# A change to a kernel

A Trainium2 kernel in raw Bass. Each change is traced through the code before it is run; then its result is given, and at the end why.

## The inputs

From the reference program:

~~~python
D_MODEL = 1024
BATCH = 1
SEQ = 512
DEPTH = 2
CHUNK = 64
N_META = 16
Q_BLOCK = 128
HEAD_DIM = 64
DIFF_WIDTH = D_MODEL // 2
FOX_WIDTH = D_MODEL - DIFF_WIDTH
DIFF_HEADS = DIFF_WIDTH // (2 * HEAD_DIM)
FOX_HEADS = FOX_WIDTH // HEAD_DIM
ROT_DIM = HEAD_DIM // 4
ROPE_THETA = 500000.0
RMS_EPS = 1e-6
SUBLN_EPS = 1e-5
COL_SIZES = (DIFF_WIDTH, DIFF_WIDTH, DIFF_WIDTH, DIFF_WIDTH,
             FOX_WIDTH, FOX_WIDTH, FOX_WIDTH, FOX_HEADS, FOX_WIDTH)
D_IN = 4 * DIFF_WIDTH + 4 * FOX_WIDTH + FOX_HEADS
DEPTH_2 = 1
MEM_LEN = 256
NSA_HEADS = 8
NSA_KV_HEADS = 2
NSA_GROUP = NSA_HEADS // NSA_KV_HEADS
SB_HEADS = 8
MIX_WIDTH = (NSA_HEADS + SB_HEADS) * HEAD_DIM
CMP_LEN = 32
CMP_STRIDE = 16
CMP_HIDDEN = 256
SEL_BLOCK = 64
SEL_TOPK = 16
WINDOW = 512
ROT_DIM_2 = HEAD_DIM // 4
MEM_HEADS = 4
D_FF = 2816
NORM_EPS = 1e-6
NEG = -1e30
FORCE_SCORE = 1e4
KV_W = NSA_KV_HEADS * HEAD_DIM
IN_COLS = sum(IN_SPLITS)
_drawn_inputs = setup_inputs
def setup_inputs(seed=0):
    out = dict(first_inputs(seed))
    for name, value in second_inputs(seed + 1).items():
        if name != "x":
            out[name + "_2"] = value
    return out
def setup_inputs(seed=0):
    import zlib
    import numpy as np
    out = dict(_drawn_inputs(seed))
    spreads = {}
    factors = {'forget_bias': 3.593,
     'subln_gain': 5.716,
     'nsa_q_norm_2': 8.0,
     'nsa_kc_norm_2': 8.0,
     'nsa_ks_norm_2': 8.0,
     'nsa_kw_norm_2': 8.0,
     'cmp_pos_k_2': 8.0,
     'cmp_pos_v_2': 3.254,
     'mem_x_norm_2': 8.0,
     'mem_kv_norm_2': 8.0,
     'mem_q_norm_2': 8.0,
     'mem_k_norm_2': 8.0,
     'ffn2_norm_2': 3.24}
    for name, (base, spread) in spreads.items():
        noise = np.random.default_rng([zlib.crc32(name.encode()), seed]).standard_normal(out[name].shape)
        drawn = base * np.exp(spread * noise) if base else spread * noise
        out[name] = __import__('jax').numpy.asarray(drawn.astype(out[name].dtype))
    for name, factor in factors.items():
        out[name] = (out[name] * factor).astype(out[name].dtype)
    return out
~~~

## The kernel

This version passes the check below. Parts that the changes do not touch are left out, as marked.

~~~python
import math
from contextlib import ExitStack
import numpy as np
import concourse.bass as bass
from concourse import mybir
F32 = mybir.dt.float32
F32R = mybir.dt.float32r
I32 = mybir.dt.int32
ALU = mybir.AluOpType
ACT = mybir.ActivationFunctionType
AX = mybir.AxisListType
D = 1024
T = 512
M = 16
L = M + T
# ... lines 16 to 90 left out
        self.sem, self.n, self.at = sem, 0, Values()
# ... lines 92 to 110 left out
        self.e, self.seen = e, {}
    def wait_ge(self, sem, value):
        if value > self.seen.get(sem, 0):
            self.e.wait_ge(sem, value)
            self.seen[sem] = value
def program(nc, wstream, wpairs, xT, memT, pos, const, param, out):
# ... lines 117 to 120 left out
    with ctx:
# ... lines 122 to 129 left out
        w_hi, x_hi, sq, a_out = signal("w_hi"), signal("x_hi"), signal("sq"), signal("a_out")
        prob, a_flip, a_end, a_one = signal("prob"), signal("a_flip"), signal("a_end"), signal("a_one")
        acc, x_norm, v_lo, v_out, roped = signal("acc"), signal("x_norm"), signal("v_lo"), signal("v_out"), signal("roped")
        peak, v_flip, mixed, v_end, v_one = signal("peak"), signal("v_flip"), signal("mixed"), signal("v_end"), signal("v_one")
        w_lo, x_lo, p_meta, p_one = signal("w_lo"), signal("x_lo"), signal("p_meta"), signal("p_one")
# ... lines 135 to 163 left out
        xb = sb("xb", [128, 2, L])
# ... lines 165 to 167 left out
        scratch = sb("scratch", [128, 4, L])
        rst = sb("rst", [128, L])
        tmpn = sb("tmpn", [128, 2, L])
# ... lines 171 to 181 left out
        one = ExitStack()
# ... lines 183 to 202 left out
        two = ExitStack()
# ... lines 204 to 234 left out
        KM = sb("KM", [128, 4, 256], F32R, at=mem)
        KML = sb("KML", [128, 4, 256], F32R, at=mem)
        VM = sb("VM", [128, 2, 256], at=mem)
        QM = sb("QM", [128, 4, T], F32R, at=mem)
# ... lines 239 to 271 left out
        for i, (key, _, whole) in enumerate(CHUNKS):
# ... lines 273 to 360 left out
        def split_lo(e, on, p):
# ... lines 362 to 366 left out
            e.tensor_tensor(wl[p % 2][:, 0:n], raw[c % 2][:, 0:n], wh[p % 2][:, 0:n].bitcast(F32),
                            ALU.subtract).then_inc(*w_lo(p))
# ... lines 369 to 372 left out
        def split_lo_dve(e, on, p):
            c = CHUNK[PARTS[p]]
            on.wait_ge(*w_hi[p])
            e.tensor_tensor(wl[p % 2][:, 0:1024], raw[c % 2][:, 0:1024], wh[p % 2][:, 0:1024].bitcast(F32),
                            ALU.subtract).then_inc(*s_lo(*PARTS[p]))
# ... lines 378 to 381 left out
        def early_tile(e, on, key, o, n, x_hi_of, x_lo_of, src, between=None):
# ... lines 383 to 387 left out
            for j, (w, t, ready) in enumerate(((hh, th, x_hi_of), (ll, th, x_hi_of), (hh, tl, x_lo_of))):
                if w is ll:
                    on.wait_ge(*w_lo[p])
                for k in range(KT):
                    on.wait_ge(*ready(k))
# ... lines 393 to 398 left out
        def feature_tile(e, on, key, o, n, c0, x, src=None, nk=KT, col=None, last=True):
# ... lines 400 to 432 left out
        def norm_pe(e, on, st, n, halves, k0, a0, extra=None):
# ... lines 434 to 448 left out
        def gained_hi(e, on, st, k, src, gain, dh, *ready):
            for s in ready:
                on.wait_ge(*s)
            e.activation(dh, src, ACT.Copy, scale=gain).then_inc(*x_hi(st, k))
        def gained_lo(e, on, st, k, src, gain, dh, dl):
            on.wait_ge(*x_hi[st, k])
            e.scalar_tensor_tensor(dl, src, gain, dh.bitcast(F32), ALU.mult, ALU.subtract).then_inc(*v_lo(st, k))
        def turned_scale_pe(e, on, st, firsts, r, of=(0, 2, 4, 6)):
# ... lines 457 to 467 left out
        def pair(key, of=(0, 2, 4, 6)):
# ... lines 469 to 479 left out
        def square(e, on, st, k, src, ready, free):
# ... lines 481 to 483 left out
            e.activation(scratch[:, k % 2 if k else summed_at(st), 0:n], src, ACT.Square).then_inc(*sq(st, k))
        def slot_free(st, k, first):
            return first[k] if k < 3 else [acc[st, k - 2]]
        def add_square(e, on, st, k, n):
            if k:
# ... lines 489 to 492 left out
                e.tensor_tensor(total, total, scratch[:, k % 2, 0:n], ALU.add).then_inc(*acc(st, k))
# ... lines 494 to 504 left out
        def swap_rows(e, on, key):
            i, n, made = swap_source(key)
            on.wait_ge(*made)
            if i >= 2:
                on.wait_ge(*roped[SWAPS[i - 2] + ("sin",)])
            else:
                on.wait_ge(*p_one["swap clear"])
            for b in (0, 64):
                for to, of in ((b, b + 8), (b + 8, b)):
                    e.dma_start(xs[to:to + 8, i % 2, 0:n], xb[of:of + 8, i % 2, 0:n]).then_inc(d_swap[i % 2], 16)
        def rope_dve(e, on, key):
# ... lines 516 to 529 left out
            else:
                on.wait_ge(*p_one["clear", l, 0])
# ... lines 532 to 535 left out
        def meta_sum(e, on, v, l, ncols):
            ps, s = token_out(v, l, 0, ncols), tmpn[0:16, 0, 0:ncols]
            on.wait_ge(*token_done(v, l, 0, 5))
            e.tensor_copy(s, ps[32:48]).then_inc(*v_one("meta low", v, l))
# ... lines 540 to 543 left out
        def token_pe(e, on, v, l, ncols, x, firsts, until, src=None, of=tuple(range(8))):
# ... lines 545 to 630 left out
        def last_values_act(e, on, l):
            for i in (1, 3):
                on.wait_ge(*token_done("vb0", l, i, 5))
                on.wait_ge(*v_one["rt", "n%d" % l])
                e.activation(VB[:, i, 0:256], token_out("vb0", l, i, 256), ACT.Copy, scale=rT[:, i:i + 1]).then_inc(
                    *a_out("vb0", l, i))
        def last_values_dve(e, on, l):
            for i in (0, 2, 4):
                n = 128 if i else 16
                on.wait_ge(*p_one["clear"])
# ... lines 641 to 644 left out
        def proj_act(e, on, l):
# ... lines 646 to 659 left out
            for c in range(2):
                v = "va%d" % c
                split_hi(e, on, PART[v, l, 0] + 2)
                for i in (1, 3):
                    on.wait_ge(*token_done(v, l, i, 5))
                    on.wait_ge(*v_one["rt", st])
                    e.activation(VA[:, i, 256 * c:256 * c + 256], token_out(v, l, i, 256), ACT.Copy,
                                 scale=rT[:, i:i + 1]).then_inc(*a_out(v, l, i))
# ... lines 668 to 675 left out
            for c in range(8):
# ... lines 677 to 680 left out
                e.activation(G[:, c, c0:c0 + n], G[:, c, c0:c0 + n], ACT.Silu).then_inc(*a_out(*key))
                if c == 0:
                    on.wait_ge(*v_one["scan", l])
                    e.activation(NCh[0:8, :], Pb1[0:8, 1, :], ACT.Copy).then_inc(*a_one("nch", l))
            e.preload_act_table_set(LN_EXP)
        def proj_dve(e, on, l):
# ... lines 687 to 689 left out
            for j, (kind, c) in enumerate(FEATS):
# ... lines 691 to 705 left out
                elif kind == "fq":
                    on.wait_ge(*p_one["clear", l, 1])
# ... lines 708 to 715 left out
                if j == 3:
                    turned_scale_dve(e, on, st, 5, rT)
                    on.wait_ge(*x_hi[st, KT - 1])
                    on.wait_ge(*v_lo[st, KT - 1])
                    on.wait_ge(*p_one["meta rows"])
# ... lines 721 to 724 left out
            for c in range(2):
                v = "va%d" % c
                for i in (0, 2, 4):
                    n = 16 if i == 0 else 128
                    on.wait_ge(*p_one["clear"])
# ... lines 730 to 733 left out
            for i in range(5):
# ... lines 735 to 737 left out
                on.wait_ge(*p_one["clear"])
# ... lines 739 to 745 left out
            e.scalar_tensor_tensor(b_, z_, 0.0, a_, ALU.min, ALU.subtract).then_inc(*v_one("forget", l))
# ... lines 747 to 759 left out
            e.tensor_tensor_scan(ncm, onesr, PS[0:8, 512 * b + 112:512 * b + 640], 0.0, ALU.mult,
                                 ALU.subtract).then_inc(*v_one("scan", l))
            gate(1)
            on.wait_ge(*a_one["nch", l])
            e.tensor_tensor(NCh[32:40, :], ncm, NCh[0:8, :].bitcast(F32), ALU.subtract).then_inc(*v_one("ncl", l))
# ... lines 765 to 775 left out
        def lambda_dve(e, on):
            for l in range(2):
                b = 8 * l
                on.wait_ge(*a_one["lam", l])
                e.tensor_tensor(small[:, b + 4:b + 5], small[:, b + 3:b + 4], small[:, b + 2:b + 3],
                                ALU.subtract).then_inc(*v_one("lam", l, 2))
# ... lines 782 to 786 left out
        def proj_pool(e, on, l):
            st = "n%d" % l
            if l:
                on.wait_ge(*tile["wout", 0, 7])
                for q, Q in enumerate(Q_of[l]):
                    e.memset(Q[:, :, :], 0.0).then_inc(*p_one("clear", l, q))
# ... lines 793 to 887 left out
        def attention_pe(e, on, plan):
# ... lines 889 to 891 left out
            for s in range(plan.steps):
# ... lines 893 to 903 left out
                for u in plan.flips.get(s - 1, []):
# ... lines 905 to 907 left out
                    if u not in range(len(units)):
                        on.wait_ge(*p_one["meta values", plan.layer])
                    on.wait_ge(*plan.copied(u))
                    if u == plan.jobs[0] and plan.layer is not None:
                        on.wait_ge(*v_out["vb0", plan.layer, 4])
                        on.wait_ge(*a_out["vb0", plan.layer, 3])
# ... lines 914 to 922 left out
        def attention_act(e, on, plan):
            units, name = plan.units, plan.name
            for s in range(plan.steps):
# ... lines 926 to 941 left out
                for u in plan.flips.get(s, []):
                    if not plan.on_dve[u]:
# ... lines 944 to 947 left out
                        e.activation(plan.PT[i % 2][:, 0:n], PS[:, lo:lo + n], ACT.Copy).then_inc(*a_flip(name, u))
                for key, k in plan.ends.get(s, []):
                    end_act(e, on, plan, key, k)
        def attention_dve(e, on, plan):
# ... lines 952 to 961 left out
            for s in range(plan.steps):
# ... lines 963 to 977 left out
                if 0 <= u < len(units) and units[u].pair:
                    q0, q, n = units[u - 1].total[0], units[u].total[0], units[u].n
                    p0, p1 = plan.slot(u - 1)[:, 0:n], plan.slot(u)[:, 0:n]
# ... lines 981 to 987 left out
                    e.scalar_tensor_tensor(p0, p1, q, p0, ALU.mult, ALU.add).then_inc(*mixed(name, u))
                for key, k in plan.ends.get(s, []):
                    end_dve(e, on, plan, key, k)
        def meta_values_pool(e, on, l):
# ... lines 992 to 998 left out
            e.memset(PM["diff"], 0.0).then_inc(*p_one("meta clear", l))
            on.wait_ge(*p_one["meta clear", l])
# ... lines 1001 to 1011 left out
            w.then_inc(*p_one("meta values", l))
            on.wait_ge(*p_one["meta values", l])
# ... lines 1014 to 1075 left out
        def end_act(e, on, plan, key, k):
# ... lines 1077 to 1099 left out
            elif (key[0], k) in (("diff", 5), ("fox", 2), ("mem", 2), ("nsa1", 5)):
# ... lines 1101 to 1108 left out
                e.activation(dh[:, t0:t0 + ntile, c0:c0 + nq], ending(f, ntile, nq), ACT.Copy).then_inc(*x_hi("ao", *key))
# ... lines 1110 to 1195 left out
        def end_low(e, on, key, signal_):
# ... lines 1197 to 1202 left out
            e.tensor_tensor(dl[:, t0:t0 + ntile, c0:c0 + nq], ending(f, ntile, nq),
                            dh[:, t0:t0 + ntile, c0:c0 + nq].bitcast(F32), ALU.subtract).then_inc(*signal_("ao", *key))
# ... lines 1205 to 1238 left out
        def meta_dve(e, on, key, k):
# ... lines 1240 to 1245 left out
            if k == 1:
# ... lines 1247 to 1251 left out
                e.tensor_tensor(P3, three(ps, 8), mx.unsqueeze(2).to_broadcast([16, 8, 16]), ALU.subtract).then_inc(
# ... lines 1253 to 1276 left out
        def layer_plan(l):
# ... lines 1278 to 1289 left out
            for kind, i, m in [(kind, i, m + q) for kind, i, m in pairs for q in range(2)]:
# ... lines 1291 to 1310 left out
                units.append(Unit(
                    terms=terms, n=n, o0=112, banks=banks_of(u, wide, range(3 if beside_meta else 4)),
                    ready=[(v_one, ("ncl", l))], total=(rs[:, 2 * fox + i % 2, m:m + 1], was), group=key,
# ... lines 1314 to 1326 left out
        def residual_pe(e, on, name, x, n, c0, put, src=None):
# ... lines 1328 to 1332 left out
        def layer_ao(l, i=3):
            def ready(k):
# ... lines 1335 to 1357 left out
        def wout_act(e, on, l):
            n, c0 = shape(l, "out")
            st = "n1" if l == 0 else "fin"
            for c in range(KT):
# ... lines 1362 to 1366 left out
                if l:
                    dst = xb[:, c % 2, 0:T] if c else scratch[:, 3, 0:T]
                    if c > 2:
                        on.wait_ge(*acc["gain", c - 2])
                    e.activation(dst, src, ACT.Square, scale=P_("g_final", c, c + 1)).then_inc(*sq("gain", c))
        def wout_dve(e, on, l):
            n, c0 = shape(l, "out")
            st = "n1" if l == 0 else "fin"
            for c in range(KT):
# ... lines 1376 to 1378 left out
                dst = three(h[:, c, c0:c0 + n], halves)
                e.tensor_tensor(dst, dst, out_of(key, n), ALU.add).then_inc(*v_out(*key))
# ... lines 1381 to 1383 left out
                if l and c:
# ... lines 1385 to 1387 left out
                    e.tensor_tensor(scratch[:, 3, 0:T], scratch[:, 3, 0:T], xb[:, c % 2, 0:T], ALU.add).then_inc(
                        *acc("gain", c))
        def parts_pool(e, on, first, last):
            for q in range(PART[first], PART[last] + 1):
                split_lo(e, on, q + 2)
        r2 = scratch[:, 2, 0:T]
        def final_pe(e, on):
# ... lines 1395 to 1397 left out
            e.matmul(ps, C("mean"), scratch[:, 3, 0:T], start=True, stop=True).then_inc(*one_mm("gain"))
# ... lines 1399 to 1431 left out
        def mixed_high(e, on, st, i):
            on.wait_ge(*x_norm[(st,) + MADE[i]])
            e.activation(mixed_rows(XSh, i), MIXED[i], ACT.Copy).then_inc(*x_hi(st, "x", i))
        def mixed_dve(e, on, st):
            r, _ = token_scale(st)
            def low(i):
                on.wait_ge(*x_norm[(st,) + MADE[i]])
                on.wait_ge(*x_hi[st, "x", i])
                e.tensor_tensor(mixed_rows(XSl, i), MIXED[i], mixed_rows(XSh, i).bitcast(F32), ALU.subtract).then_inc(
# ... lines 1441 to 1446 left out
            def turn_(i):
                if i == 1:
                    on.wait_ge(*x_norm[st, "n", 3])
                    n = e.tensor_tensor(t1_, B11, B12, ALU.subtract)
                elif i == 3:
                    on.wait_ge(*x_norm[st, "n", 7])
                    on.wait_ge(*x_norm[st, "t", 1])
                    n = e.scalar_tensor_tensor(t2_, t1_, -1.0, B22, ALU.mult, ALU.subtract)
                elif i == 4:
                    on.wait_ge(*x_norm[st, "t", 3])
                    on.wait_ge(*v_lo[st, "x", 1])
                    on.wait_ge(*x_hi[st, "x", 1])
                    n = e.tensor_tensor(t1_, B22, B12, ALU.subtract)
                else:
                    on.wait_ge(*x_norm[st, "t", 4])
                    n = e.scalar_tensor_tensor(B12, t2_, -1.0, B21, ALU.mult, ALU.subtract)
                n.then_inc(*x_norm(st, "t", i))
# ... lines 1464 to 1473 left out
        def pair_high(e, on, st, q):
# ... lines 1475 to 1479 left out
            e.activation(pair_wh[half_at(st, q)][:, 0:1024], src[:, 0:1024], ACT.Copy).then_inc(*s_hi(st, u, i))
        def pair_low(e, on, st, q):
# ... lines 1482 to 1485 left out
            e.tensor_tensor(pair_wl[s][:, 0:1024], src[:, 0:1024], pair_wh[s][:, 0:1024].bitcast(F32),
                            ALU.subtract).then_inc(*s_lo(st, u, i))
        def pair_sum(e, on, st, u, name):
            of = {role: pair_raw[s][:, 0:1024] for role, s in HOME[u].items()}
            if name == "a":
# ... lines 1491 to 1494 left out
                dst, x, y = of["a"], of["21"], of["22"]
            elif name == "c":
                on.wait_ge(*pair_loaded(st, u, "11"))
                on.wait_ge(*w_sum[st, "a", u])
                dst, x, y = of["21"], of["21"], of["11"]
            elif name == "b":
# ... lines 1501 to 1503 left out
                dst, x, y = of["11"], of["11"], of["a"]
            else:
# ... lines 1506 to 1508 left out
                dst, x, y = of["12"], of["12"], of["11"]
            e.tensor_tensor(dst, x, y, ALU.add).then_inc(*w_sum(st, name, u))
        def pairs_pe(e, on, st):
            for q in range(7 * PAIRS):
# ... lines 1513 to 1516 left out
                on.wait_ge(*v_lo[st, "x", i])
# ... lines 1518 to 1526 left out
        def pair_gates(e, on, st, u):
# ... lines 1528 to 1533 left out
            e.activation(three(gates_, 4), three(ends, 4)[:, :, 0:256], ACT.Silu).then_inc(*a_out(st, "pair", u))
        def pairs_act(e, on, st):
            n = 7 * PAIRS
            for q in range(n):
                u, i = q // 7, q % 7
                if i == 1:
# ... lines 1540 to 1542 left out
                    e.activation(alone, pair_out(u, 0), ACT.Copy).then_inc(*a_out(st, "first", u))
# ... lines 1544 to 1551 left out
        def pairs_dve(e, on, st, low):
# ... lines 1553 to 1561 left out
            def products(u):
                f = PLAIN + 2 * u
                on.wait_ge(*a_out[st, "pair", u])
# ... lines 1565 to 1569 left out
            for q in range(n):
# ... lines 1571 to 1579 left out
                if i == 3:
                    ready = [v_out[st, "hidden", u - 1]] if u else []
# ... lines 1582 to 1605 left out
        def act_high(e, on, st, f):
            on.wait_ge(*(tile[st, "pair", PAIRS - 1, f // 2] if f < OUTER else tile[st + "k", f - OUTER]))
            on.wait_ge(*act_made(st, f))
            e.activation(act_at(XSh, f), hidden(f), ACT.Copy).then_inc(*x_hi(st, "act", f))
        def act_low(e, on, st, f):
            on.wait_ge(*x_hi[st, "act", f])
            on.wait_ge(*act_made(st, f))
            e.tensor_tensor(act_at(XSl, f), hidden(f), act_at(XSh, f).bitcast(F32), ALU.subtract).then_inc(
# ... lines 1614 to 1618 left out
        def ffn_pe(e, on, st):
# ... lines 1620 to 1631 left out
            for f in range(FT):
                on.wait_ge(*x_hi[st, "act", f])
                on.wait_ge(*v_lo[st, "act", f])
# ... lines 1635 to 1653 left out
        def ffn_act(e, on, st):
# ... lines 1655 to 1661 left out
            for f in range(PLAIN):
# ... lines 1663 to 1668 left out
                e.activation(xb[:, f % 2, 0:T], xb[:, f % 2, 0:T], ACT.Silu).then_inc(*a_out(st, "silu", f))
# ... lines 1670 to 1687 left out
        def ffn_dve(e, on, st):
            r, scaled = token_scale(st)
            on.wait_ge(*scaled)
            normal_rows, low, turn_ = mixed_dve(e, on, st)
            def scaled_out(f):
# ... lines 1693 to 1696 left out
                e.tensor_tensor(xb[:, f % 2, 0:T], PS[:, 512 * b:512 * b + 512], r, ALU.mult).then_inc(
                    *v_out(st, "gate", f))
                on.wait_ge(*tile[st + "u", f])
                e.tensor_tensor(tmpn[:, f % 2, 0:T], PS[:, 512 * b + 512:512 * b + 1024], r, ALU.mult).then_inc(
                    *v_out(st, "up", f))
            def product(f):
                on.wait_ge(*v_out[st, "up", f])
                on.wait_ge(*a_out[st, "silu", f])
                e.tensor_tensor(hidden(f), xb[:, f % 2, 0:T], tmpn[:, f % 2, 0:T], ALU.mult).then_inc(
# ... lines 1706 to 1712 left out
            low(0)
# ... lines 1714 to 1716 left out
            low(1)
# ... lines 1718 to 1720 left out
            low(2)
            turn_(4)
            product(1)
            low(3)
# ... lines 1725 to 1727 left out
            low(4)
# ... lines 1729 to 1737 left out
            pairs_dve(e, on, st, low)
# ... lines 1739 to 1761 left out
        def ffn_pool(e, on, st):
# ... lines 1763 to 1766 left out
            parts_pool(e, on, (st + "k", 0), (st + "d", 7))
# ... lines 1768 to 1779 left out
        posi = scratch[:, 3, 0:T].bitcast(I32)
        def rotary_dve(e, on):
            ang, kk_, mm_ = scratch[:, 0, 0:T], scratch[:, 1, 0:T], scratch[:, 3, 0:T]
# ... lines 1783 to 1802 left out
        def rotary_act(e, on):
            on.wait_ge(*v_one["angles"])
            e.activation(sin2, scratch[:, 0, 0:T], ACT.Sin).then_inc(*a_one("sin"))
            on.wait_ge(*v_one["shifted"])
            e.activation(cos2, scratch[:, 3, 0:T], ACT.Sin).then_inc(*a_one("cos"))
        SINGLES, TOKENS, HOOKED, HELD = (0, 1, 2, 3, 4, 5), (0, 1, 2, 3, 4), (5,), 6
        MIX = [("nq", 0), ("qs", 0), ("nq", 1), ("qs", 1), ("nq", 2), ("qs", 2), ("nq", 3), ("qs", 3), ("nk", 0), ("nk", 1)]
        NORMED = [x for x in MIX if x[0][0] == "n"]
        SWAPS = [(kind, l, c) for l in range(2) for kind in ("dq", "dk") for c in range(4)]
        def hooks(j):
            found = [("rope", MIX[j - 3])] if 3 <= j < 13 and MIX[j - 3] in NORMED else []
            return found + ([("norm", MIX[j - 1])] if 1 <= j < 11 and MIX[j - 1] in NORMED else [])
        def head_gain(key):
# ... lines 1816 to 1831 stand in the diff
        def head_out_dve(e, on, key, r):
            n, x_, _ = head_cols(key)
            on.wait_ge(*tile[key])
            xb_read(on, key)
            e.tensor_tensor(x_, PS[:, 512 * bank[key]:512 * bank[key] + n], r, ALU.mult).then_inc(*v_out(*key))
        def head_square_act(e, on, key, free):
            n, x_, s = head_cols(key)
            for s_ in free:
                on.wait_ge(*s_)
            on.wait_ge(*v_out[key])
            e.activation(s, x_, ACT.Square).then_inc(*sq(*key))
        def head_norm_pe(e, on, key, of):
            n, _, s = head_cols(key)
# ... lines 1845 to 1847 left out
        def head_norm_act(e, on, key):
            n, _, s = head_cols(key)
# ... lines 1850 to 1854 left out
        def head_rope_pe(e, on, key, of):
            n, x_, _ = head_cols(key)
            ps = claim(on, pair(("rope",) + key, of), 1, roped[key + ("sin",)])
            on.wait_ge(*x_norm[key])
            e.matmul(ps[:, 0:n], C("rot"), x_, start=True, stop=True).then_inc(*rot(*key))
        def head_norm_dve(e, on, key):
            n, x_, s = head_cols(key)
            on.wait_ge(*a_one[("scale",) + key])
            on.wait_ge(*v_one["lam"])
            e.scalar_tensor_tensor(x_, x_, head_gain(key), s, ALU.mult, ALU.mult).then_inc(*x_norm(*key))
# ... lines 1865 to 1874 left out
        def head_rope_dve(e, on, key):
            n, x_, _ = head_cols(key)
            u, v = scratch[:, 0, 0:n], scratch[:, 1, 0:n]
            i = NORMED.index(key)
            if i:
                on.wait_ge(*a_out[NORMED[i - 1] + ("high", 1)])
                on.wait_ge(*roped[NORMED[i - 1] + ("low",)])
            on.wait_ge(*x_norm[key])
# ... lines 1883 to 1890 left out
        def head_low_dve(e, on, key):
            u = scratch[:, 0, 0:head_cols(key)[0]]
            for g, (p0, p1, highs, lows) in enumerate(highs_lows(key)):
                on.wait_ge(*a_out[key + ("high", g)])
                on.wait_ge(*roped[key + ("add",)])
                for j, dst in enumerate(lows):
                    r = e.tensor_tensor(dst, u[p0:p1, :], highs[0].bitcast(F32), ALU.subtract)
            r.then_inc(*roped(*key, "low"))
        def head_rope_act(e, on, key):
            n, _, _ = head_cols(key)
            on.wait_ge(*roped[key + ("add",)])
            for g, (p0, p1, highs, lows) in enumerate(highs_lows(key)):
                for dst in highs:
                    r = e.activation(dst, scratch[p0:p1, 0, 0:n], ACT.Copy)
                r.then_inc(*a_out(*key, "high", g))
# ... lines 1906 to 1911 left out
        def hooks_dve(e, on, j, between=None):
# ... lines 1913 to 1922 left out
        def mix_pe(e, on):
# ... lines 1924 to 1931 left out
            for j, key in enumerate(MIX):
# ... lines 1933 to 1937 left out
            for v in range(3):
                for half in token_pe(e, on, "nv", v, 264, x, starts2, lambda i: (a_out["nv", v, i],), of=TOKENS):
# ... lines 1940 to 1947 left out
        def mix_act(e, on):
# ... lines 1949 to 1952 left out
            for j, key in enumerate(MIX):
                split_hi(e, on, PART[key] + 2)
                hooks_act(e, on, j)
                if key in NORMED:
                    i = NORMED.index(key)
                    head_square_act(e, on, key, [x_norm[NORMED[i - 1]]] if i else [])
# ... lines 1959 to 1962 left out
            def gates_out(v, i):
# ... lines 1964 to 1967 left out
                else:
                    on.wait_ge(*v_one["rt"])
                    e.activation(VSW[:, i, :], ps[:, 0:256], ACT.Copy, scale=rT[:, i:i + 1])
                e.activation(Gt[:, i, 8 * v:8 * v + 8], ps[:, 256:264], ACT.Exp, scale=rTneg[:, i:i + 1]).then_inc(
                    *a_out("nv", v, i))
# ... lines 1973 to 1984 left out
            e.activation(strictR, C("strictT"), ACT.Copy).then_inc(*a_one("strict"))
            for c in range(4):
                split_hi(e, on, PART["ks", c] + 2)
        def mix_dve(e, on):
# ... lines 1989 to 1995 left out
            for s in range(2):
# ... lines 1997 to 2000 left out
                for g, (a, b) in enumerate(((0, 64), (64, 128))):
# ... lines 2002 to 2005 left out
                on.wait_ge(*p_one["y"])
# ... lines 2007 to 2057 left out
            on.wait_ge(*a_out["nv", 2, 3])
# ... lines 2059 to 2065 left out
        def mix_pool(e, on):
            on.wait_ge(*tile["ffn1d", 7])
            e.memset(Y[0][:, :, 64:66, :], 0.0)
            e.memset(Y[1][:, :, 64:66, :], 0.0).then_inc(*p_one("y"))
# ... lines 2070 to 2086 left out
        def keys_pe(e, on, k):
            if k == 0:
# ... lines 2089 to 2093 left out
                r.then_inc(*one_mm("keys", 0))
# ... lines 2095 to 2099 left out
                r.then_inc(*one_mm("keys", 1))
            elif k == 1:
                ps = claim(on, HELD, 1, a_one["keys", 2])
                on.wait_ge(*a_one["keys", 1])
                e.matmul(ps[:, 0:64], C("blk"), k2, start=True, stop=True).then_inc(*one_mm("keys", 2))
            else:
                ps = claim(on, HELD, 1, v_one["keys", "sin"])
                on.wait_ge(*v_one["keys", "norm"])
                e.matmul(ps[:, 0:64], C("rot"), x_, start=True, stop=True).then_inc(*one_mm("keys", 3))
        def keys_act(e, on, k):
            ps = PS[:, 512 * HELD:512 * HELD + 64]
            if k == 0:
                on.wait_ge(*one_mm["keys", 0])
                e.activation(x_, ps, ACT.Copy).then_inc(*a_one("keys", 0))
                on.wait_ge(*a_one.now())
                e.activation(k2, x_, ACT.Square).then_inc(*a_one("keys", 1))
            elif k == 1:
                on.wait_ge(*one_mm["keys", 2])
                e.activation(k2, ps, ACT.Ln, bias=1e-6).then_inc(*a_one("keys", 2))
                on.wait_ge(*a_one.now())
                e.activation(k2, k2, ACT.Exp, scale=-0.5).then_inc(*a_one("keys", 3))
        def keys_dve(e, on, k):
            ce = small[:, 64:192].rearrange("p (c h n) -> p c h n", c=2, h=2)
            if k == 0:
# ... lines 2124 to 2131 left out
                on.wait_ge(*one_mm["keys", 1])
# ... lines 2133 to 2137 left out
            elif k == 1:
                on.wait_ge(*a_one["keys", 3])
                e.scalar_tensor_tensor(x_, x_, P_("g_kc"), k2, ALU.mult, ALU.mult).then_inc(*v_one("keys", "norm"))
            else:
                u, v = scratch[:, 0, 0:64], scratch[:, 1, 0:64]
                on.wait_ge(*v_one["keys", "norm"])
                on.wait_ge(*v_one["ends", 1])
                on.wait_ge(*a_out["nk", 1, "high", 1])
                on.wait_ge(*roped["nk", 1, "low"])
                e.tensor_tensor(u, x_, small[:, 64:128], ALU.mult).then_inc(*v_one("keys", "cos"))
                on.wait_ge(*one_mm["keys", 3])
# ... lines 2149 to 2151 left out
                e.tensor_tensor(k2, u, v, ALU.add).then_inc(*v_one("keys", "add"))
# ... lines 2153 to 2183 left out
        def compressed_act(e, on, i, k):
            ps = PS[:, 512 * ONE_BANK:512 * ONE_BANK + 512]
            if k == 2:
                on.wait_ge(*v_one["cmp", i, "sub"])
                e.activation(scratch[:, 0, 0:256], scratch[:, 0, 0:256], ACT.Exp).then_inc(*a_one("cmp", i, "exp"))
            elif k == 5:
                on.wait_ge(*one_mm["cmp", i, "flip"])
                e.activation(scratch[:, 1, 0:256], ps[:, 0:256], ACT.Copy).then_inc(*a_one("cmp", i, "flip"))
            elif k == 7:
# ... lines 2193 to 2195 left out
                e.activation(OA[:, i % 2, :], ps, ACT.Copy).then_inc(*a_one("cmp", i, "out"))
        def compressed_dve(e, on, i, k):
# ... lines 2198 to 2204 left out
            elif k == 2:
                on.wait_ge(*v_one["cmp", i, "max"])
                e.tensor_tensor(P3, S3, mx.unsqueeze(2).to_broadcast([128, 8, 32]), ALU.subtract).then_inc(
# ... lines 2208 to 2256 left out
        def nsa_plan():
            units, begins = [], []
            for i in range(4):
# ... lines 2260 to 2262 left out
                for br in range(2):
                    key, c0, n = ("nsa%d" % br, i), 128 * i, 128 * (i + 1)
                    for m in range(8):
# ... lines 2266 to 2270 left out
                        units.append(Unit(
                            terms=terms, n=n, o0=0, banks=(u % 3, 1),
                            ready=[(a_out, ("nk", 1, "high", 1)), (roped, ("nk", 1, "low")), (v_one, ("gates", 1))],
# ... lines 2274 to 2286 left out
        def sb_pe(e, on):
# ... lines 2288 to 2298 left out
            for k in range(len(SB) + 3):
# ... lines 2300 to 2312 left out
                if k >= 3 and SB[k - 3][1] == 0:
                    a = SB[k - 3][0]
                    u, t_ = a % 2, a // 2
                    if u == 0:
                        claim(on, 6 + t_ % 2, 1, a_out["sb", "out", t_])
# ... lines 2318 to 2324 left out
        def sb_act(e, on):
            for k in range(len(SB) + 3):
                if k < len(SB):
# ... lines 2328 to 2330 left out
                    e.activation(e_, e_, ACT.Exp).then_inc(*a_out("sb", "exp", a, j))
                    on.wait_ge(*a_out["sb", "exp", a, j])
                    e.activation(e_, e_, ACT.Ln, bias=1.0).then_inc(*a_out("sb", "ln", a, j))
# ... lines 2334 to 2337 left out
                if k >= 3 and SB[k - 3][1] == 0 and SB[k - 3][0] % 2:
# ... lines 2339 to 2343 left out
                    e.activation(fin[:, f, 0:T], PS[:, 512 * (6 + t_ % 2):512 * (7 + t_ % 2)], ACT.Copy).then_inc(
                        *a_out("sb", "out", t_))
                    on.wait_ge(*a_out.now())
                    e.activation(xh[:, 4 + t_, M:L], fin[:, f, 0:T], ACT.Copy).then_inc(*x_hi("ao", "sb", t_))
        def sb_dve(e, on):
            for k in range(len(SB) + 3):
# ... lines 2350 to 2361 left out
                if 1 <= k < len(SB) + 1:
# ... lines 2363 to 2365 left out
                    on.wait_ge(*a_out["sb", "ln", a, j])
# ... lines 2367 to 2369 left out
                if 2 <= k < len(SB) + 2:
# ... lines 2371 to 2379 left out
                    elif j:
# ... lines 2381 to 2385 left out
        def sb_pool(e, on):
            for t_ in range(4):
                f, _ = place(("sb", t_))
                on.wait_ge(*x_hi["ao", "sb", t_])
                e.tensor_tensor(xl[:, 4 + t_, M:L], fin[:, f, 0:T], xh[:, 4 + t_, M:L].bitcast(F32),
                                ALU.subtract).then_inc(*x_lo("ao", "sb", t_))
        def mix_ao(k):
            return [s["ao", "nsa1", 3] if k < 4 else s["ao", "sb", k - 4] for s in (x_hi, x_lo)]
        def memory_pe(e, on):
# ... lines 2395 to 2397 left out
            for c in range(2):
                claim(on, pair(("mk", c), SINGLES), 1, v_out["mk", c])
                feature_tile(e, on, ("mk", c), out_of(("mk", c), 256), 256, 0, normed("memkv"), (mh, ml))
            norm_pe(e, on, "memx", T, 1, pair("memx", SINGLES), SUMMED("memx"))
            for c in range(2):
                claim(on, pair(("mq", c), SINGLES), 1, v_out["mq", c])
                feature_tile(e, on, ("mq", c), out_of(("mq", c), T), T, 0, normed("memx"), (xmh, xml))
                if c == 0:
                    head_norm_pe(e, on, ("mk", 0), SINGLES)
                    head_norm_pe(e, on, ("mk", 1), SINGLES)
                else:
                    head_norm_pe(e, on, ("mq", 0), SINGLES)
            for half in token_pe(e, on, "mv", 0, 256, normed("memkv"), [0, 128], lambda i: (a_out["mv", 0, i],),
                                 (mh, ml), SINGLES):
                if half == 0:
                    turned_scale_pe(e, on, "memkv", [0, 128], rstm, SINGLES)
                    head_norm_pe(e, on, ("mq", 1), SINGLES)
# ... lines 2415 to 2429 left out
                mo_cols(m, 0, 384, 2)
                if m == 0:
                    end_pe(e, on, plans["mem"], *plans["mem"].held)
            for m in range(3):
                mo_cols(m, 384, T, 3).then_inc(*rows("mo", m))
            for m in range(3, KT):
                claim(on, pair(("mo", m), SINGLES), 1, v_out["mo", m])
                mo_cols(m, 0, T, 3).then_inc(*(rows("mo", m) if m % 4 < 3 else tile("mo", m // 4)))
        def memory_high_act(e, on, key):
# ... lines 2439 to 2465 stand in the diff
            for c in range(KT):
                split_hi(e, on, PART["wout2", c] + 2)
                gained_hi(e, on, "memx", c, h[:, c, M:L], P_("g_memx", c, c + 1), xmh[:, c, :], v_out["wout2", c])
                square(e, on, "memx", c, h[:, c, M:L], [v_out["wout2", c]], slot_free("memx", c, {0: [], 1: [], 2: []}))
                for k in (2 * c - 2, 2 * c - 1) if 1 <= c < 5 else ():
                    gained_hi(e, on, "memkv", k, hm[:, k, :], P_("g_memkv", k, k + 1), mh[:, k, :], (d_mem, 16))
                    if k > 1:
                        on.wait_ge(*acc["mem", k - 1])
                    dst = scratch[:, 3, 256:512] if k else scratch[:, 3, 0:256]
                    e.activation(dst, hm[:, k, :], ACT.Square).then_inc(*sq("mem", k))
                if c == 6:
                    norm_act_scale(e, on, "memkv", 256, 1, bank["memkv"], 0, rstm[:, :])
            for c in range(2):
                split_hi(e, on, PART["mk", c] + 2)
                head_square_act(e, on, ("mk", c), [sums["memkv", 0, 0]])
            norm_act_scale(e, on, "memx", T, 1, bank["memx"], 0, rst[:, 0:T])
            split_hi(e, on, PART["mq", 0] + 2)
# ... lines 2483 to 2494 stand in the diff
            for i in range(2):
                on.wait_ge(*token_done("mv", 0, i, 2))
                on.wait_ge(*v_one["rt", "memkv"])
                e.activation(VM[:, i, :], token_out("mv", 0, i, 256), ACT.Copy, scale=rTm[:, i:i + 1]).then_inc(
                    *a_out("mv", 0, i))
            split_hi(e, on, PART["mv", 0, 1] + 2)
            attention_act(e, on, plans["mem"])
            for half in range(2):
                for m in range(4 * half, 4 * half + 4):
# ... lines 2504 to 2508 left out
        def memory_dve(e, on):
            for c in range(KT):
# ... lines 2511 to 2516 left out
                for k in (2 * c - 2, 2 * c - 1) if 1 <= c < 5 else ():
                    gained_lo(e, on, "memkv", k, hm[:, k, :], P_("g_memkv", k, k + 1), mh[:, k, :], ml[:, k, :])
                    if k:
                        on.wait_ge(*sq["mem", k])
                        if k > 1:
                            on.wait_ge(*acc["mem", k - 1])
                        e.tensor_tensor(scratch[:, 3, 0:256], scratch[:, 3, 0:256], scratch[:, 3, 256:512],
                                        ALU.add).then_inc(*acc("mem", k))
            on.wait_ge(*a_one["memkv", "scale"])
            head_out_dve(e, on, ("mk", 0), rstm[:, :])
            head_out_dve(e, on, ("mk", 1), rstm[:, :])
            on.wait_ge(*a_one["memx", "scale"])
# ... lines 2529 to 2542 stand in the diff
                    on.wait_ge(*mo_done(m))
                    e.tensor_tensor(h[:, m, M:L], h[:, m, M:L], PS[:, 512 * bank["mo", m]:512 * bank["mo", m] + T],
                                    ALU.add).then_inc(*v_out("mo", m))
                if m:
                    gained_lo(e, on, "ffn2", m - 1, h[:, m - 1, M:L], P_("g_ffn2", m - 1, m), xh[:, m - 1, M:L],
                              xl[:, m - 1, M:L])
                    add_square(e, on, "ffn2", m - 1, T)
        def memory_pool(e, on):
            for c in range(KT):
                split_lo(e, on, PART["wout2", c] + 2)
            parts_pool(e, on, ("mk", 0), ("mv", 0, 1))
            attention_pool(e, on, plans["mem"])
            for half in range(2):
                split_lo(e, on, PART["mo", half] + 2)
        def mem_plan():
            units = []
            for i in range(4):
                key, c0 = ("mem", i), 128 * i
                order[key] = len(order)
                out_at[key] = 5 + i % 2
                for m in range(4):
                    u = len(units)
                    units.append(Unit(
# ... lines 2566 to 2572 stand in the diff
                        out_bank=out_at[key]))
                last_unit[key] = len(units) - 1
            return Plan("mem", units, [Pb3], PT3, (3, 4), [(tile, ("mq", 1))], [])
        plans = {0: layer_plan(0), 1: layer_plan(1), "nsa": nsa_plan()}
        for t_ in range(4):
            order["sb", t_] = len(order)
        plans["mem"] = mem_plan()
        def tensor(e, on):
            on.wait_ge(*v_one["warm"])
            on.wait_ge(*v_one["psum", 7])
            for _ in range(22):
                e.matmul(PS[:, 512 * 7:512 * 7 + 128], tmpn[:, 0, 0:128], tmpn[:, 0, 0:128], start=True, stop=True)
# ... lines 2585 to 2595 left out
        def scalar(e, on):
# ... lines 2597 to 2605 left out
            e.activation(identR[:, :], xb[:, 0, 0:128], ACT.Copy)
            e.activation(maskR[:, :], xb[:, 0, 128:328], ACT.Copy).then_inc(*a_one("ident"))
# ... lines 2608 to 2617 left out
        def vector(e, on):
            e.memset(tmpn[:, 0, 0:128], 0.0).then_inc(*v_one("warm"))
# ... lines 2620 to 2641 left out
        def gpsimd(e, on):
            e.memset(xm[:, :, :].bitcast(F32), 0.0).then_inc(*p_one("meta rows"))
            split_lo(e, on, 0)
            split_lo(e, on, 1)
            e.memset(xs[:, :, :], 0.0).then_inc(*p_one("swap clear"))
            e.memset(QB[:, :, :], 0.0).then_inc(*p_one("clear", 0, 1))
            e.memset(QA[:, :, :], 0.0).then_inc(*p_one("clear", 0, 0))
# ... lines 2649 to 2651 left out
            e.memset(LF[:, :, :], 0.0).then_inc(*p_one("clear"))
            for l in range(2):
                proj_pool(e, on, l)
                attention_pool(e, on, plans[l])
                parts_pool(e, on, ("wout", l, 0), ("wout", l, 7))
# ... lines 2657 to 2670 left out
        def sync(e, on):
# ... lines 2672 to 2678 left out
            e.dma_start(xb[:, 0, 0:NC0], const[:, 0:NC0]).then_inc(d_mats, 16)
# ... lines 2680 to 2692 left out
            on.wait_ge(*a_out["sb", "out", 3])
# ... lines 2694 to 2752 left out
    seen = (16 * n[None, None, :] + 31 <= q) & (n[None, None, :] < 31)
# ... lines 2754 to 2774 left out
    at, out = 0, []
# ... lines 2776 to 2877 left out
~~~

## The check

Each version is built for the chip and then run in the instruction-level simulator with its race detector on. The run must end, and the outputs must be finite and agree with the reference within bounds. A version can fail by a data race, a semaphore race, a deadlock, NaN or inf, wrong values, a read of memory that it has not written, or a refusal by the build. The simulator fills memory that was never written with NaN and refuses most reads of bytes that still belong to an earlier tile. The race detector takes semaphore waits and drains, with what follows from them, as order. Queue order serves between TensorE's matmuls and transposes, except in the row-tile case below; on another engine it does not order a compute instruction's write after an earlier compute instruction's read, whatever the distance. It also counts as data races, when nothing orders them, two engines on one PSUM bank and 32-partition quadrant, reads included; two matmuls from different row tiles of one tiling mode into one bank and quadrant; and two Pool instructions in which different Q7 cores both read or both write the same 16 partitions, the cores being counted from each operand's start partition. A wait on an engine's compute instruction covers its earlier compute instructions. Most reads of SBUF or PSUM bytes last written under another tensor's name are refused, padding included.

## Change 1, to the kernel above

~~~diff
--- before.py
+++ after.py
@@ -1816,16 +1816,14 @@
             return {"nq": gq8, "mq": gmq8, "mk": P_("g_mk")}.get(key[0]) if key[0] != "nk" else \
                 P_("g_ks") if key[1] == 0 else P_("g_kw")
         def xb_read(on, key):
-            if key == ("mq", 1):
-                on.wait_ge(*v_lo["mk", 1])
-            elif key in NORMED[2:]:
+            if key in NORMED[2:]:
                 was = NORMED[NORMED.index(key) - 2]
                 on.wait_ge(*roped[was + ("cos",)])
                 on.wait_ge(*rot[was])
         def head_cols(key):
             kind, c = key
             if kind == "mk":
-                return 256, xb[:, 0, 256 * c:256 * c + 256], scratch[:, 3, 256 * c:256 * c + 256]
+                return 256, tmpn[:, 0, 256 * c:256 * c + 256], scratch[:, 3, 256 * c:256 * c + 256]
             if kind == "mq":
                 return T, xb[:, 1 - c, 0:T], scratch[:, c, 0:T]
             return T, xb[:, NORMED.index(key) % 2, 0:T], scratch[:, 3, 0:T]
@@ -2439,27 +2437,24 @@
             kind, c = key
             on.wait_ge(*x_norm[key])
             for j, (p0, p1) in enumerate(((0, 64), (64, 128))):
-                src = head_cols(key)[1][p0:p1]
-                if kind == "mq":
-                    r = e.activation(QM[p0:p1, 2 * c + j, :], src, ACT.Copy)
-                else:
-                    e.activation(KM[p0:p1, 2 * c + j, :], src, ACT.Copy)
-                    r = e.activation(KM[64 - p0:128 - p0, 2 * c + j, :], src, ACT.Copy)
-            r.then_inc(*a_out(*key, "high"))
+                to, src = (QM if kind == "mq" else KM)[:, 2 * c + j, :], head_cols(key)[1][p0:p1]
+                r = e.activation(to[p0:p1], src, ACT.Copy)
+                if kind == "mk":
+                    r = e.activation(to[64 - p0:128 - p0], src, ACT.Copy)
+                r.then_inc(*a_out(*key, "high", j))
         def memory_low_dve(e, on, key):
             kind, c = key
-            on.wait_ge(*x_norm[key])
-            on.wait_ge(*a_out[key + ("high",)])
             for j, (p0, p1) in enumerate(((0, 64), (64, 128))):
-                src = head_cols(key)[1][p0:p1]
+                on.wait_ge(*x_norm[key])
+                on.wait_ge(*a_out[key + ("high", j)])
                 if kind == "mq":
                     high, lows = QM[p0:p1, 2 * c + j, :], [QM[64 - p0:128 - p0, 2 * c + j, :]]
                 else:
                     low = KML[:, 2 * c + j, :]
                     high, lows = KM[p0:p1, 2 * c + j, :], [low[p0:p1], low[64 - p0:128 - p0]]
                 for dst in lows:
-                    r = e.tensor_tensor(dst, src, high.bitcast(F32), ALU.subtract)
-            r.then_inc(*v_lo(*key))
+                    r = e.tensor_tensor(dst, head_cols(key)[1][p0:p1], high.bitcast(F32), ALU.subtract)
+                r.then_inc(*v_lo(*key, j))
         def mo_done(m):
             return rows["mo", m] if m % 4 < 3 else tile["mo", m // 4]
         def memory_act(e, on):
@@ -2483,12 +2478,12 @@
             head_square_act(e, on, ("mq", 0), [sums["memx", 0, 0]])
             head_norm_act(e, on, ("mk", 0))
             head_norm_act(e, on, ("mk", 1))
-            for c in range(2):
-                memory_high_act(e, on, ("mk", c))
+            memory_high_act(e, on, ("mk", 0))
             split_hi(e, on, PART["mq", 1] + 2)
             head_norm_act(e, on, ("mq", 0))
             head_square_act(e, on, ("mq", 1), [sums["memx", 0, 0]])
             memory_high_act(e, on, ("mq", 0))
+            memory_high_act(e, on, ("mk", 1))
             split_hi(e, on, PART["mv", 0, 0] + 2)
             head_norm_act(e, on, ("mq", 1))
             memory_high_act(e, on, ("mq", 1))
@@ -2529,14 +2524,15 @@
             head_out_dve(e, on, ("mq", 0), rst[:, 0:T])
             for c in range(2):
                 head_norm_dve(e, on, ("mk", c))
-            for c in range(2):
-                memory_low_dve(e, on, ("mk", c))
+            memory_low_dve(e, on, ("mk", 0))
             head_out_dve(e, on, ("mq", 1), rst[:, 0:T])
             for c in range(2):
                 head_norm_dve(e, on, ("mq", c))
                 if c == 0:
                     turned_scale_dve(e, on, "memkv", 2, rTm)
                 memory_low_dve(e, on, ("mq", c))
+                if c == 0:
+                    memory_low_dve(e, on, ("mk", 1))
             attention_dve(e, on, plans["mem"])
             for m in range(KT + 1):
                 if m < KT:
@@ -2566,7 +2562,7 @@
                         terms=[(QM[:, m, c0:c0 + 128], KM[:, m, :], 0, 256, True, False),
                                (QM[:, m, c0:c0 + 128], KML[:, m, :], 0, 256, False, True)],
                         n=256, o0=0, banks=(u % 3, 1),
-                        ready=[(v_lo, ("mk", 1)), (a_out, ("mq", m // 2, "high")), (v_lo, ("mq", m // 2))],
+                        ready=[(v_lo, ("mk", m // 2, 1)), (v_lo, ("mq", m // 2, m % 2))],
                         total=(rs[:, i % 2, m:m + 1], [(v_end, ("mem", i - 2, "recip"))] if i >= 2 else []), group=key,
                         blocks=[(0, 128), (128, 256)], value=lambda j, rows_, m=m: VM[:, j, 64 * m:64 * m + 64],
                         cols=(64 * m, 64 * m + 64), ahead=2, job=1, third=3, first=m == 0, last=m == 3,
~~~

### Trace

1. Hunks in order.
 - `xb_read`: the `("mq", 1)` wait on `v_lo["mk", 1]` goes.
 - `head_cols`: mk columns move from `xb[:, 0, 256c:256c+256]` to `tmpn[:, 0, 256c:256c+256]`.
 - `memory_high_act`: one `a_out(*key, "high", j)` per half j instead of one per key. KM and QM are written.
 - `memory_low_dve`: waits per half, and one `v_lo(*key, j)` per half. KML and QM are written.
 - `memory_act`: the mk 1 high moves after the mq 0 high.
 - `memory_dve`: the mk 1 low moves after the mq 0 low.
 - `mem_plan`: `ready` becomes `v_lo ("mk", m//2, 1)` and `v_lo ("mq", m//2, m%2)`.

2. `xb_read`. Which accesses to xb did the removed wait guard? mq 1 lies in `xb[:, 1 - c, 0:T]` = `xb[:, 0, 0:512]`, and mk 0 and mk 1 used to fill the same 512 columns. The mk values are now in tmpn, so the wait's stated subject is gone. For older accesses of `xb[:, 0]`: the version before let `head_out_dve(("mk", 0))` write there with only `a_one["memkv","scale"]`, `tile["mk",0]` and `xb_read`, which does nothing for mk. The mq 1 write now follows those same waits on Vector, and also `tile["mq",1]`. Its writer is later than the old one, so it is ordered after at least as much. mq 0 keeps `xb[:, 1]`. The removed wait needs no replacement.

3. tmpn as the new home.
 - Bounds: tmpn is `[128, 2, L]` with L = 528, and the mk columns reach 512.
 - Who writes the bytes first? `head_out_dve` does: `e.tensor_tensor(x_, PS[...], r, ALU.mult)` under the name tmpn, with r = `rstm[:, :]`, 256 wide as before. PSUM in, SBUF out on Vector is legal, and the read side has one PSUM tensor.
 - Older readers of tmpn: printed uses are the warm-up memset and matmuls, `meta_sum`, and the ffn `up` and `product` lines. `product` reads tmpn on Vector in FFN1, and queue order alone would not order a later Vector write after it. Its result feeds `act_high`, then the FFN matmuls, then the whole mix, `wout2`, and `tile["mk", 0]`, on which `head_out_dve` waits. The chain closes it.
 - Uses inside lines left out of the memory stage cannot be settled here. No printed line of `memory_act`, `memory_dve` or `memory_pe` names tmpn otherwise.

4. In-place chain on tmpn. `head_square_act` waits `v_out[key]` and reads `x_`; it writes `scratch[:, 3, 256c...]`, unchanged. `head_norm_dve` writes `x_` in place after `a_one[("scale",)+key]`, which follows the sum matmul and that square on ACT. So the Vector write is after ACT's read and after Vector's own `head_out` write. Then ACT reads after `x_norm[key]`. Does FFN2 overwrite tmpn too soon? `scaled_out` writes `tmpn[:, f % 2]` on Vector. ACT's high reads were awaited by `a_out[key + ("high", j)]` inside `memory_low_dve`. Vector's own low reads end in `v_lo("mk", c, j)`; PE waits on those for units, and Vector's later waits on `mo_done` follow those matmuls. Ordered.

5. `memory_high_act` by hand.
 - mk, c = 0, j = 0: `to = KM[:, 0, :]`; rows 0:64 from src 0:64, then rows 64:128 from the same src; the second carries `a_out("mk", 0, "high", 0)`.
 - j = 1: `KM[:, 1, :]`, rows 64:128, then 0:64, increment `("mk",0,"high",1)`.
 - mk, c = 1, j = 1: index 3, the last of 4.
 - mq, c = 1, j = 0: QM index 2, rows 0:64 only, `r` is the single copy.
 The first mk copy has no increment, but a wait on an engine's compute instruction covers its earlier compute instructions. The slices are the same addresses as the old direct indexing; only the spelling differs.

6. `memory_low_dve` by hand. j = 0: waits `x_norm[key]` and `a_out[..., "high", 0]`. For mk it writes `KML[0:64, 2c]` and `KML[64:128, 2c]` from src rows 0:64 minus `KM[0:64, 2c]`; for mq it writes `QM[64:128, 2c]`. Both inputs start at partition p0, so they share a quadrant. Could the half-by-half wait let j = 0 touch data ACT is still making for j = 1? j = 1 of mq writes head 2c+1 at rows 64:128, while Vector's j = 0 write is head 2c: different bytes. The mk halves likewise use different heads. Closed.

7. Names. The recorded keys are `("mk", c, "high", j)` and `("mk", c, j)`; the waits build `key + ("high", j)` and `("mk", m // 2, 1)`, `("mq", m // 2, m % 2)`. All match. The old keys `v_lo["mk", 1]` and `a_out["mq", c, "high"]` appear in no other printed line. ACT alone increments `a_out` and Vector alone `v_lo`, in program order, so the extra increments stay monotonic on each.

8. Deadlock, following the reordered queues.
 - ACT: norm mk0, norm mk1, high mk0, split for mq 1 + 2, norm mq0, square mq1, high mq0, high mk1, split, norm mq1, high mq1.
 - Vector: norms mk0 and mk1, low mk0, out mq1, norm mq0, turned scale, low mq0, low mk1, norm mq1, low mq1.
 - Low mk0 needs high mk0: ACT reaches it after x_norm mk0. Out mq1 needs `tile["mq",1]`; PE issues that after the mk norm matmuls.
 - Square mq1 needs out mq1: it comes after low mk0 on Vector, which needs only high mk0, already earlier on ACT. Norm mq0 on Vector needs ACT's scale mq0, fed by PE after the mq1 tile.
 - Turned scale needs PE after half 0 of mv, whose loads precede it. Low mq0 needs high mq0, which needs norm mq0: earlier on Vector. Low mk1 needs high mk1: the next ACT item, whose `x_norm` is long done.
 - ACT's norm mq1 needs PE's sum from square mq1, also earlier on ACT. Vector's norm mq1 needs that scale. No cycle appears.

9. `mem_plan` units. m = 0: reads `QM[:, 0]`, `KM[:, 0]`, `KML[:, 0]`; waits v_lo mk 0,1 and mq 0,0. Rows 0:64 of QM come from ACT and 64:128 from Vector. Is the dropped direct `a_out` wait missed? Vector waited `a_out["mq",0,"high",0]` before the low, so the v_lo wait carries ACT's write with it. KM is carried the same way by `a_out["mk",0,"high",1]`. m = 1: mq 0,1. m = 2: mk 1,1 and mq 1,0. m = 3: mq 1,1 and mk 1,1, which covers both mk halves. Last trip i = 3 has the same keys, already met.

10. Does unit 0's earlier start open a PSUM conflict in banks 0 to 2? The old unit 0 waited `v_lo mq 0`; the new one waits `mq 0,0`. Relative to before, what no longer precedes it is the mk 1 high and low and the second mq 0 half. Those read and write SBUF only, so no bank release depended on them. Claims inside `attention_pe` are among the left-out lines and are unaltered.

11. Weighing. The riskiest new access is the mk write to `tmpn[:, 0, 0:512]` together with the write of mq 1 into `xb[:, 0]` without its wait. The first is ordered by `tile["mk", c]` and the `a_one` scale. The second follows since mk no longer lives in xb. Waits per half match the bytes each half touches. No fault was found; the remaining risk is an unseen use of tmpn or of an old key. The forecast is a pass.

Verdict before the run: it passes the check (chance of passing: 90 in 100).

### Result

The version passed the check. It also gave the right result on a Trainium2 chip.

## Why change 1 passed

A near version failed with a data race:

~~~text
RaceCondition: Serialization hazard (Pool instruction with Q7 core 4 writing SBUF partitions 64-79 then Pool instruction with Q7 core 0 writing SBUF partitions 64-79): the earlier instruction is Pool instruction #290 and engine Pool is only synchronized with Pool instructions through #288 when the current instruction issues; two Q7 cores both reading, or both writing, the same 16 SBUF partitions at the same time can corrupt data and hang the Pool engine (seen on trn2 hardware). Make the Pool engine wait for the earlier instruction's completion before it issues the current one.
Earlier instruction:
[cut]
~~~

From that version to this one (the hunks that bear on the fault; 3 others are left out):

~~~diff
--- before.py
+++ after.py
@@ -2438,6 +2438,9 @@
             on.wait_ge(*x_norm[key])
             for j, (p0, p1) in enumerate(((0, 64), (64, 128))):
-                dst = (QM if kind == "mq" else KM)[p0:p1, 2 * c + j, :]
-                e.activation(dst, head_cols(key)[1][p0:p1], ACT.Copy).then_inc(*a_out(*key, "high", j))
+                to, src = (QM if kind == "mq" else KM)[:, 2 * c + j, :], head_cols(key)[1][p0:p1]
+                r = e.activation(to[p0:p1], src, ACT.Copy)
+                if kind == "mk":
+                    r = e.activation(to[64 - p0:128 - p0], src, ACT.Copy)
+                r.then_inc(*a_out(*key, "high", j))
         def memory_low_dve(e, on, key):
             kind, c = key
@@ -2446,17 +2449,11 @@
                 on.wait_ge(*a_out[key + ("high", j)])
                 if kind == "mq":
-                    dst, high = QM[64 - p0:128 - p0, 2 * c + j, :], QM[p0:p1, 2 * c + j, :]
+                    high, lows = QM[p0:p1, 2 * c + j, :], [QM[64 - p0:128 - p0, 2 * c + j, :]]
                 else:
-                    dst, high = KML[p0:p1, 2 * c + j, :], KM[p0:p1, 2 * c + j, :]
-                e.tensor_tensor(dst, head_cols(key)[1][p0:p1], high.bitcast(F32), ALU.subtract).then_inc(
-                    *v_lo(*key, j))
-        def memory_twice_pool(e, on):
-            for c in range(2):
-                for t, made in ((KM, a_out["mk", c, "high", 1]), (KML, v_lo["mk", c, 1])):
-                    on.wait_ge(*made)
-                    for j, p0 in enumerate((0, 64)):
-                        r = e.tensor_copy(t[64 - p0:128 - p0, 2 * c + j, :],
-                                          t[p0:p0 + 64, 2 * c + j, :].bitcast(F32))
-            r.then_inc(*p_one("keys twice"))
+                    low = KML[:, 2 * c + j, :]
+                    high, lows = KM[p0:p1, 2 * c + j, :], [low[p0:p1], low[64 - p0:128 - p0]]
+                for dst in lows:
+                    r = e.tensor_tensor(dst, head_cols(key)[1][p0:p1], high.bitcast(F32), ALU.subtract)
+                r.then_inc(*v_lo(*key, j))
         def mo_done(m):
             return rows["mo", m] if m % 4 < 3 else tile["mo", m // 4]
@@ -2549,7 +2547,5 @@
             for c in range(KT):
                 split_lo(e, on, PART["wout2", c] + 2)
-            parts_pool(e, on, ("mk", 0), ("mq", 0))
-            memory_twice_pool(e, on)
-            parts_pool(e, on, ("mq", 1), ("mv", 0, 1))
+            parts_pool(e, on, ("mk", 0), ("mv", 0, 1))
             attention_pool(e, on, plans["mem"])
             for half in range(2):
@@ -2567,5 +2563,5 @@
                                (QM[:, m, c0:c0 + 128], KML[:, m, :], 0, 256, False, True)],
                         n=256, o0=0, banks=(u % 3, 1),
-                        ready=[(p_one, "keys twice"), (v_lo, ("mq", m // 2, m % 2))],
+                        ready=[(v_lo, ("mk", m // 2, 1)), (v_lo, ("mq", m // 2, m % 2))],
                         total=(rs[:, i % 2, m:m + 1], [(v_end, ("mem", i - 2, "recip"))] if i >= 2 else []), group=key,
                         blocks=[(0, 128), (128, 256)], value=lambda j, rows_, m=m: VM[:, j, 64 * m:64 * m + 64],
~~~

The place most easily broken is the copy of each `mk` half to the other 64 partitions. Here ACT makes it for KM, `r = e.activation(to[64 - p0:128 - p0], src, ACT.Copy)`, and Vector for KML, through `low[64 - p0:128 - p0]`. The semaphores `("high", j)` and `v_lo(*key, j)` follow the last write, so `ready=[(v_lo, ("mk", m // 2, 1)), ...]` carries both.

The near version gave these copies to Pool in `memory_twice_pool`, whose `t[64 - p0:128 - p0, ...]` starts at partition 64 when p0 = 0. Cores count from the operand's start, so core 0 writes 64-79. A Pool instruction over all 128 partitions, such as `split_lo`, writes 64-79 with core 4. The message names that clash: #290, then a core 0 write, with Pool ordered only through #288. Likely the pair is a `split_lo` from `parts_pool(e, on, ("mk", 0), ("mq", 0))` and the first copy. The waits on ACT and Vector signals did not cover #290. The buffers may differ; the message's rule goes by partitions.

In this version `parts_pool(e, on, ("mk", 0), ("mv", 0, 1))` has no shifted copy inside it. The message calls the hazard real on trn2; no chip run of the near version is shown.

The trace in hindsight. The forecast was right. Steps 5, 6 and 9 decided it: both halves of KM and KML are written before the increment on which the units wait. 

Steps 3, 4, 8 and 10 rest partly on left-out lines: other uses of tmpn, the body of `head_norm_act`, the turned scale, and the claims in `attention_pe`. The pass settles those doubts in the simulator, and the chip gave the right result in its run. The trace weighed no Pool core hazard; the change adds no Pool instruction, so nothing there needed closing.

To carry over. When a copy between partition halves is placed on Pool, count the Q7 cores from each operand's start partition and look for a Pool completion wait against neighbouring Pool instructions on those partitions, even in other buffers. When signals are split per half, check that each follows the last write of that half.
